# A change to a kernel

A Trainium2 kernel in Tile. Each change is traced through the code before it is run; then its result is given, and at the end why.

## The inputs

From the reference program:

~~~python
D_MODEL = 1024
BATCH = 1
SEQ = 512
DEPTH = 2
DEC_BATCH = 8
DEC_SEQ = 4
PAST_LEN = 1024
PAGE_SIZE = 128
N_A_LAYERS = DEPTH // 2
N_B_LAYERS = DEPTH - N_A_LAYERS
N_HEADS = 16
KV_HEADS = 4
GROUP = N_HEADS // KV_HEADS
HEAD_DIM = 64
CONV_W = 31
D_FF = -(-8 * D_MODEL // (3 * 256)) * 256
CMP_BLOCK = 32
SEL_BLOCK = 64
N_SEL = 16
WINDOW = 512
PHI_HIDDEN = 128
N_BUCKETS = 32
MAX_DISTANCE = 1024
Q_BLOCK = 128
EPS = 1e-6
NEG = -1e30
FORCE = 1e4
kernel_name = 'yoco_conformer_nsa_decoder_step'
~~~

The reference program's inputs, by name, type and shape:

~~~text
x_prompt: float32 [1, 512, 1024]
x_sample: float32 [8, 4, 1024]
c_prompt: float32 [1, 1024]
c_sample: float32 [8, 1024]
cache_kv_cmp: float32 [80, 128, 2, 4, 64]
cache_kv_sel: float32 [80, 128, 2, 4, 64]
cache_kv_win: float32 [8, 512, 2, 4, 64]
state_conv: float32 [1, 8, 30, 1024]
page_table: int32 [8, 8]
w_ada: float32 [2, 2, 1024, 3072]
b_ada: float32 [2, 2, 3072]
norm_g: float32 [2, 2, 1024]
w_pw1: float32 [1, 1024, 2048]
b_pw1: float32 [1, 2048]
w_dw: float32 [1, 31, 1024]
b_dw: float32 [1, 1024]
ln_g: float32 [1, 1024]
ln_b: float32 [1, 1024]
w_pw2: float32 [1, 1024, 1024]
b_pw2: float32 [1, 1024]
g_kv: float32 [1024]
w_kv: float32 [1024, 1536]
w_phi1: float32 [2, 2048, 128]
b_phi1: float32 [2, 128]
w_phi2: float32 [2, 128, 64]
b_phi2: float32 [2, 64]
pe_cmp: float32 [2, 32, 64]
w_qg: float32 [1, 1024, 1072]
w_o: float32 [1, 1024, 1024]
rel_table: float32 [32, 16]
w_gate: float32 [2, 1024, 2816]
w_up: float32 [2, 1024, 2816]
w_down: float32 [2, 2816, 1024]
final_g: float32 [1024]
~~~

## The kernel

This version passes the check below. Parts that the changes do not touch are left out, as marked.

~~~python
import numpy as np
import concourse.bass as bass
import concourse.tile as tile
from concourse import mybir
F32 = mybir.dt.float32
F32R = mybir.dt.float32r
I32 = mybir.dt.int32
AF = mybir.ActivationFunctionType
ALU = mybir.AluOpType
AX = mybir.AxisListType
P = 128
D = 1024
KT = D // P
SEQ = 512
NB = 8
DS = 4
NS = NB * DS
TOK = SEQ + NS
C0 = 256
C1 = TOK - C0
H = 16
G = 4
R = 4
HD = 64
CW = 31
# ... lines 26 to 30 left out
FMIN = -3.0e38
# ... lines 32 to 42 left out
def shape_constants():
# ... lines 44 to 77 left out
    line = np.zeros((33, RL + FL), f)
    line[:32] = (bucket_of(ld)[None, :] == np.arange(32)[:, None]) & (ld >= 0)[None, :]
    line[32] = ld < 0
    return names, {"c_nrev": nrev, "c_erow": np.ascontiguousarray(e.reshape(P, 4 * P)[:NS]), "c_small": small, "c_onehot": oh, "c_mask": mk, "c_line": line}
class Kernel:
    def __init__(self, tc, A, names, dump=None):
        self.tc, self.nc, self.A, self.names = tc, tc.nc, A, names
        self.dump_ = dump
# ... lines 86 to 92 stand in the diff
    def evac(self, out, in_):
        self.flip ^= 1
        if self.flip:
            self.s.copy(out, in_)
        else:
            self.v.tensor_copy(out, in_)
    def bank(self, name="t"):
        return self.pst.tile([P, 512], F32, name="t")
    def pair(self):
        return self.psg.tile([P, 2, 512], F32, name="g")
    def transpose(self, out, in_):
        n = in_.shape[0]
        self.te.transpose(out, in_, self.ident[:n, :n])
    def weights(self, src, ncols=P):
        raw = self.wp.tile([P, KT, P], F32, name="raw", bufs=4)
        hi = self.wp.tile([P, KT, P], F32R, name="whi", bufs=2)
        lo = self.wp.tile([P, KT, P], F32R, name="wlo", bufs=2)
        k = src.shape[1]
        if ncols < P:
            self.g.memset(raw[:, :k, :], 0.0)
        self.sy.dma_start(raw[:, :k, :ncols], src)
# ... lines 114 to 130 stand in the diff
        n = A["c_small"].shape[1]
        small = cp.tile([P, n], F32, name="c_small")
        self.s.dma_start(small, A["c_small"])
        for k, at, w in self.names:
            setattr(self, k, small[:, at:at + w])
        self.ones = cp.tile([P, P], F32, name="ones")
        self.v.memset(self.ones, 1.0)
        self.eps = cp.tile([P, 1], F32, name="eps")
        self.v.memset(self.eps, EPS)
        self.x = cp.tile([P, KT, TOK], F32, name="x")
        self.h_hi = cp.tile([P, KT, TOK], F32R, name="h_hi")
        self.h_lo = cp.tile([P, KT, TOK], F32R, name="h_lo")
# ... lines 143 to 172 left out
        pt = self.bank()
# ... lines 174 to 176 left out
        pt = self.bank()
# ... lines 178 to 180 left out
        pt = self.bank()
# ... lines 182 to 221 left out
                pr = sp.tile([P, 4, DS, CW - 1], F32, name="pr", bufs=2)
# ... lines 223 to 226 left out
    def ada_steps(self, m, part):
        src = self.A["w_ada"].rearrange("l i k n -> (l i) k n")[m]
        pa = self.bank()
        for k in range(KT):
            raw = self.wp.tile([P, KT, P], F32, name="raw", bufs=4)
# ... lines 232 to 240 left out
        pt = self.bank()
# ... lines 242 to 247 left out
        if part == 1:
            mm = self.mod[:, m, 1]
            self.v.tensor_scalar(mm, mm, 1.0, None, op0=ALU.add)
            self.v.tensor_tensor(out=mm, in0=mm, in1=self.norm_g[:, m].unsqueeze(2).broadcast_to([P, KT, 9]), op=ALU.mult)
        yield
    def ada(self, m, part):
        for _ in self.ada_steps(m, part):
            pass
    def add_square(self, acc, src, f):
# ... lines 257 to 288 stand in the diff
    def modulated(self, m, rstd):
        a, b = self.mod[:, m, 1], self.mod[:, m, 0]
        for f in range(KT):
            t = self.tp.tile([P, TOK], F32, name="ht", bufs=3)
            self.v.scalar_tensor_tensor(out=t[:, :SEQ], in0=self.x[:, f, :SEQ], scalar=a[:, f, 0:1], in1=rstd[:, :SEQ],
                                        op0=ALU.mult, op1=ALU.mult)
            self.s.activation(self.h_hi[:, f, :SEQ], t[:, :SEQ], AF.Identity, bias=b[:, f, 0:1])
# ... lines 296 to 307 left out
    def scaled_split(self, gvec, rstd):
        for f in range(KT):
            t = self.tp.tile([P, TOK], F32, name="ht", bufs=3)
            self.v.scalar_tensor_tensor(out=t, in0=self.x[:, f, :], scalar=gvec[:, f:f + 1], in1=rstd, op0=ALU.mult, op1=ALU.mult)
            self.s.copy(self.h_hi[:, f, :], t)
            self.v.tensor_tensor(out=self.h_lo[:, f, :], in0=t, in1=self.h_hi[:, f, :].bitcast(F32), op=ALU.subtract)
    def residual(self, m, f, pg):
# ... lines 315 to 321 stand in the diff
        self.v.tensor_tensor(out=self.x[:, f, SEQ:], in0=self.x[:, f, SEQ:], in1=t, op=ALU.add)
    def conv_layer(self, pool):
        A = self.A
        v, s, g = self.v, self.s, self.g
        y = pool.tile([P, KT, TOK], F32, name="y")
        ut = pool.tile([P, KT, CW - 1], F32, name="ut")
        un = pool.tile([P, KT, NB, 2 * DS - 1], F32, name="un")
        g.memset(un[:, :, :, :DS - 1], 0.0)
        wsrc = A["w_pw1"][0].rearrange("(k p) n -> p k n", p=P)
        ups = []
# ... lines 332 to 339 stand in the diff
            sg = self.tp.tile([P, TOK], F32, name="ht", bufs=3)
            s.activation(sg[:, :SEQ].rearrange("p (a n) -> p a n", a=2), pg[:, 0:2, :C0], AF.Sigmoid, bias=self.b_pw1[:, 8 + f:9 + f])
            s.activation(sg[:, SEQ:], pg[:, 1, C0:C1], AF.Sigmoid, bias=self.b_pw1[:, 8 + f:9 + f])
            v.scalar_tensor_tensor(out=up[:, CW - 1:].rearrange("p (a n) -> p a n", a=2), in0=pa[:, 0:2, :C0],
                                   scalar=self.b_pw1[:, f:f + 1], in1=sg[:, :SEQ].rearrange("p (a n) -> p a n", a=2),
                                   op0=ALU.add, op1=ALU.mult)
            v.scalar_tensor_tensor(out=un[:, f, :, DS - 1:], in0=pa[:, 1, C0:C1].rearrange("p (b t) -> p b t", t=DS),
# ... lines 347 to 351 left out
            pr = self.tp.tile([P, NB, DS, DS], F32, name="pr", bufs=1)
# ... lines 353 to 358 left out
        for i in range(0, len(dve), 2):
            ch = [(f, self.bank()) for f in dve[i:i + 2]]
            for j in range(CW):
                for f, ps in ch:
# ... lines 363 to 365 left out
                    else:
                        v.scalar_tensor_tensor(out=y[:, f, :SEQ] if j == CW - 1 else ps, in0=x, scalar=w, in1=ps,
                                               op0=ALU.mult, op1=ALU.add)
        for f in POOL_CONV:
                yp = y[:, f, :SEQ]
                s.activation(yp, ups[f][:, 0:SEQ], AF.Identity, scale=self.w_dw[:, 0, f:f + 1], bias=self.b_dw[:, f:f + 1])
                for j in range(1, CW):
# ... lines 373 to 379 stand in the diff
        cs = pool.tile([NS, D], F32, name="state", bufs=1)
        for f0 in range(0, KT, 4):
            pt = self.bank()
            for f in range(4):
                self.transpose(pt[:CW - 1, f * P:(f + 1) * P], ut[:, f0 + f])
            s.copy(cs[:CW - 1, f0 * P:(f0 + 4) * P], pt[:CW - 1, :])
# ... lines 386 to 398 left out
        return y, acc
    def layer_norm_out(self, pool, y, acc):
        A = self.A
        v, s, g = self.v, self.s, self.g
# ... lines 403 to 412 stand in the diff
        rstd = self.rsqrt_mean(acc2)
        for f in range(KT):
            z = self.tp.tile([P, TOK], F32, name="ht", bufs=3)
            v.tensor_tensor(out=z, in0=y[:, f], in1=rstd, op=ALU.mult)
            s.activation(z, z, AF.Silu, scale=self.ln_g[:, f:f + 1], bias=self.ln_b[:, f:f + 1])
            s.copy(self.h_hi[:, f], z)
            v.tensor_tensor(out=self.h_lo[:, f], in0=z, in1=self.h_hi[:, f].bitcast(F32), op=ALU.subtract)
        gate = self.mod[:, 0, 2]
        gb = self.tp.tile([P, KT, 9], F32, name="gb", bufs=1)
        v.tensor_tensor(out=gb, in0=gate, in1=self.b_pw2.unsqueeze(2).broadcast_to([P, KT, 9]), op=ALU.mult)
        for f in range(KT):
            g.tensor_scalar(self.x[:, f, :SEQ], self.x[:, f, :SEQ], gb[:, f, 0:1], None, op0=ALU.add)
# ... lines 425 to 433 stand in the diff
        between = iter(between)
        a_hi = pool.tile([P, KT, TOK], F32R, name="a_hi", bufs=1)
        a_lo = pool.tile([P, KT, TOK], F32R, name="a_lo", bufs=1)
        gs = A["w_gate"][l].rearrange("(k p) n -> p k n", p=P)
        us = A["w_up"][l].rearrange("(k p) n -> p k n", p=P)
        ds = A["w_down"][l].rearrange("(k p) n -> p k n", p=P)
        for lo, hi in ((0, 8), (8, 16), (16, FT)):
# ... lines 441 to 454 stand in the diff
                w = self.weights(ds[:, lo:hi, f * P:(f + 1) * P])
                self.residual(m, f, self.product(w, a_hi, a_lo, hi - lo))
                next(between, None)
                next(between, None)
        for _ in between:
            pass
    def compress_weights(self, pool):
        A = self.A
        with self.tc.issue_after(self.first_ada):
            self.compress_loads(pool)
        pt = self.bank()
# ... lines 466 to 468 left out
    def compress_loads(self, pool):
        A = self.A
# ... lines 471 to 473 left out
        cp = self.cp
# ... lines 475 to 479 left out
        self.b2k = cp.tile([P, 1], F32, name="b2k")
        b2 = A["b_phi2"][0].rearrange("(d o) -> d o", o=1)
        for d in range(2):
            self.sy.dma_start(self.b2k[d * HD:(d + 1) * HD], b2)
        self.b2v = cp.tile([P, HD], F32, name="b2v")
        self.sy.dma_start(self.b2v, A["b_phi2"][1].rearrange("(o d) -> o d", o=1).broadcast_to([P, HD]))
# ... lines 486 to 491 stand in the diff
            pid = self.nc.sync.value_load(self.ptab[0:1, k:k + 1], min_val=0, max_val=cache.shape[0] - 1)
        src = cache[(bass.ds(pid, 1),) + idx].rearrange("o q c -> (o q) c")
        if interleave:
            sv = src.rearrange("q (c x d) -> q c x d", c=2, d=HD)
            self.sy.dma_start(out[:, :, 0], sv[:, 0])
            self.page_dmas.append(self.sy.dma_start(out[:, :, 1], sv[:, 1]).ins)
        else:
            self.page_dmas.append(self.sy.dma_start(out, src).ins)
    def compress_cache(self, pool):
        A, v, s, g, te = self.A, self.v, self.s, self.g, self.te
        cache = A["cache_kv_cmp"].rearrange("n (q c) e g d -> n q (c e g d)", c=2)
        for b in range(NB):
# ... lines 504 to 507 left out
            for jp in range(4):
# ... lines 509 to 511 left out
                for e in range(2):
# ... lines 513 to 515 left out
                    dst = xts[e][:, :, :P].rearrange("p c (g j k) -> p j g k c", g=G, j=4)[:, jp]
# ... lines 517 to 546 left out
    def bias_tables(self, pool):
        A, v, s, g, te = self.A, self.v, self.s, self.g, self.te
# ... lines 549 to 573 left out
        for a in range(0, SK, 394):
            pt = self.bank()
            te.matmul(pt[:, :394], ts.rearrange("p b g t r -> p (b g t r)"), oh[:, a:a + 394], start=True, stop=False)
            te.matmul(pt[:, :394], self.trow[:4], mk[:, a:a + 394], start=False, stop=True)
            s.copy(bs[:, a:a + 394], pt[:, :394])
        g.dma_start(self.bs_d, bs)
        self.dump("bs", bs)
        self.dump("lsb", lsb)
    def queries(self, pool):
# ... lines 583 to 596 stand in the diff
                self.sy.dma_start(self.q_d[h], q.bitcast(F32))
                z = slice((gg % 2) * HD, (gg % 2) * HD + HD)
# ... lines 599 to 605 stand in the diff
            self.transpose(pt[:, q * 48:(q + 1) * 48], gf[:, q * P:(q + 1) * P])
        self.transpose(pt[:NS, 192:240], gf[:, SEQ:])
        v.tensor_copy(self.gates.rearrange("p q h -> p (q h)"), pt[:, :192])
        v.tensor_copy(self.gates_s, pt[:NS, 192:240])
        self.dump("gates", self.gates)
# ... lines 611 to 617 stand in the diff
        pa = self.bank()
        for k in range(KT):
            raw = self.wp.tile([P, KT, P], F32, name="raw", bufs=4)
            w = raw.rearrange("p a b -> p (a b)")
# ... lines 622 to 628 stand in the diff
            self.transpose(pt[:, gp * P:(gp + 1) * P], rows[:, gp * P:(gp + 1) * P])
        v.tensor_copy(self.ktn, pt[:, :256].rearrange("p (g b k n) -> p b g k n", g=2, b=2, k=2)[:, :, :, 0])
        ss, ws = A["sel_s"].rearrange("b t e g d -> (b t) e (g d)"), A["win_s"].rearrange("b t e g d -> b t e (g d)")
        for e in range(2):
            g.dma_start(ss[:, e], rows[e * 32:(e + 1) * 32])
            for b in range(NB):
                g.dma_start(ws[b, 512 - DS:, e], rows[64 + e * 32 + b * DS:64 + e * 32 + (b + 1) * DS])
        for br in range(2):
            g.dma_start(self.vtail[:, 32 + br * 4:36 + br * 4], rows[br * 64 + 32:br * 64 + 64])
    def keys_values(self, pool):
        A, v, s, g, te = self.A, self.v, self.s, self.g, self.te
        src = A["w_kv"].rearrange("(k p) n -> p k n", p=P)
        outs = (A["cmp_p"], A["sel_p"], A["win_p"])
        self.xtp = pool.tile([P, 2, 16, G, 16], F32, name="xtp")
        for br in (1, 2, 0):
            fms = []
            for q in range(4):
                e, gp = q // 2, q % 2
# ... lines 647 to 651 left out
                s.copy(fm[:, :SEQ].rearrange("p (a n) -> p a n", a=2), pk[:, 0:2, :C0])
                if not br:
                    s.copy(fm[:, SEQ:], pk[:, 1, C0:C1])
                if br and e == 0:
                    kh = pool.tile([P, SEQ], F32R, name="kh", bufs=2)
                    kl = pool.tile([P, SEQ], F32R, name="kl", bufs=2)
                    s.copy(kh, fm[:, :SEQ])
                    v.tensor_tensor(out=kl, in0=fm[:, :SEQ], in1=kh.bitcast(F32), op=ALU.subtract)
                    for i, kk in enumerate((kh, kl)):
                        dst = self.k_d[i, gp].rearrange("p (t b n) -> p t b n", t=4, b=2)[:, :, br - 1]
                        self.sy.dma_start(dst, kk.bitcast(F32).rearrange("p (t n) -> p t n", t=4))
                if br == 0:
                    for g2 in range(2):
                        for c2 in range(2):
                            src_ = fm[g2 * HD:(g2 + 1) * HD, :SEQ].rearrange("p (n c q) -> p c n q", c=16, q=2)[:, :, :, c2]
                            self.evac(self.xtp[c2 * HD:(c2 + 1) * HD, e, :, gp * 2 + g2], src_)
            po = outs[br].rearrange("o (t p) e g d -> p (o t) (e g d)", p=P)
            for t in range(0, 4, 2):
                pg = self.pair()
# ... lines 671 to 673 left out
                if br:
                    row = pool.tile([P, 2, 256], F32, name="row", bufs=3)
# ... lines 676 to 679 left out
                else:
                    for a in range(2):
                        row = pool.tile([P, 512], F32, name="row", bufs=3)
                        self.evac(row, pg[:, a])
                        g.dma_start(po[:, t + a], row)
            if br == 0:
# ... lines 686 to 688 left out
                row = pool.tile([P, 512], F32, name="row", bufs=3)
                self.evac(row[:NS], pt[:NS])
                g.dma_start(A["cmp_s"].rearrange("b t e g d -> (b t) (e g d)"), row[:NS])
    def compress_prompt(self, pool):
        v, s, g, te = self.v, self.s, self.g, self.te
        ph = self.bank()
        src = self.A["w_phi1"].rearrange("e (c p) h -> p e c h", p=P)
# ... lines 696 to 698 left out
                w = self.wp.tile([P, KT, P], F32, name="raw", bufs=4)
# ... lines 700 to 707 left out
        pt = self.bank()
# ... lines 709 to 714 left out
        po = self.bank()
# ... lines 716 to 718 left out
        for a in range(2):
            v.tensor_scalar(self.zk[:, :, a, a * 16:(a + 1) * 16], pv, self.b2k, None, op0=ALU.add)
        hr = pool.tile([P, 2, 2, R, 16], F32, name="hr", bufs=1)
        hv = hid[:, 1].rearrange("p (q g n) -> p q g n", q=2, g=2)
        for gp in range(2):
            v.tensor_copy(hr[:, gp], hv[:, gp].unsqueeze(2).broadcast_to([P, 2, R, 16]))
# ... lines 725 to 731 stand in the diff
        self.dump("zk", self.zk)
        self.dump("zv", self.zv)
    def key_steps(self, pool):
        A = self.A
        selc = A["cache_kv_sel"].rearrange("n t e g d -> n t (e g d)")
        winc = A["cache_kv_win"].rearrange("b (c p) e g d -> p b c (e g d)", p=P)
        for b in range(NB):
            for c in range(3):
# ... lines 740 to 748 left out
                for gp in range(2):
                    kt = pool.tile([P, 512], F32, name="ktr", bufs=3)
# ... lines 751 to 753 left out
    def decode_attention(self, pool):
        A, v, s, g, te = self.A, self.v, self.s, self.g, self.te
        bs = pool.tile([P, SK], F32, name="bs1")
        self.sy.dma_start(bs, self.bs_d)
        selc = A["cache_kv_sel"].rearrange("n t e g d -> n t (e g d)")
        winc = A["cache_kv_win"].rearrange("b (c p) e g d -> p b c (e g d)", p=P)
        for st in range(4):
# ... lines 761 to 768 left out
            mx = pool.tile([P, 8], F32, name="mx", bufs=2)
            sm = pool.tile([P, 4], F32, name="sm", bufs=2)
# ... lines 771 to 778 left out
            def reduce_max(k, out, in0, in1):
                v.tensor_tensor_reduce(out=out, in0=in0, in1=in1, scale=1.0, scalar=FMIN, op0=ALU.add, op1=ALU.max,
                                       accum_out=mx[:, k:k + 1])
# ... lines 782 to 795 left out
            lo = pool.tile([P, 1], F32, name="lo", bufs=2)
# ... lines 797 to 802 left out
            v.tensor_scalar(dr, self.iota, ix, NEG, op0=ALU.is_equal, op1=ALU.mult)
            def cached(chunk):
                ps = self.bank()
# ... lines 806 to 812 stand in the diff
                    for gp in range(2):
                        o = 32 * (2 * b + gp)
                        te.matmul(ps[o:o + 32, :], self.qz[:, bb[b], gp].rearrange("p g t r -> p (g t r)"), kts[2 * b + gp],
                                  start=True, stop=True)
                return ps
            def new(br):
                ps = self.bank()
# ... lines 820 to 848 left out
            po = self.bank()
            for c in range(4):
# ... lines 851 to 859 left out
                pT = pool.tile([P, 512], F32, name="pT", bufs=2)
                self.evac(pT[:n, :w * P], pt[:n, :w * P])
                for j in range(w):
# ... lines 863 to 869 stand in the diff
                        else:
                            vs = vt[:, b]
                        for gp in range(2):
                            o = 32 * (2 * b + gp)
# ... lines 874 to 880 stand in the diff
            pt = self.bank()
            self.transpose(pt[:, :P], od.rearrange("p d e -> p (d e)"))
            for rp in range(2):
                sl = slice(rp * HD, (rp + 1) * HD)
                src = pt[sl, :P].rearrange("p (b g t r q) -> p b t g r q", b=2, g=G, t=DS, r=2)[:, :, :, :, :, rp]
                for b in range(2):
                    for t in range(DS):
                        tok = bb[b] * DS + t
                        hi = self.os_hi[sl, :, tok].rearrange("p (g r) -> p g r", g=G)
                        lo = self.os_lo[sl, :, tok].rearrange("p (g r) -> p g r", g=G)
                        s.copy(hi, src[:, b, t])
                        v.tensor_tensor(out=lo, in0=src[:, b, t], in1=hi.bitcast(F32), op=ALU.subtract)
    def prompt_attention(self, pool):
        A, v, s, g, te = self.A, self.v, self.s, self.g, self.te
        lf, lr = self.line_f, self.line_r
# ... lines 896 to 902 stand in the diff
            for hh in range(8):
                o = lf.offset + (gp * 8 + hh) * FL + 1
                self.sy.dma_start(bc[hh * 16:(hh + 1) * 16], bass.AP(tensor=lf.tensor, offset=o, ap=[[32, 16], [1, SEQ]]))
            ps = self.bank()
# ... lines 907 to 932 left out
            for g2 in range(2):
                gg = gp * 2 + g2
                kh = pool.tile([P, 1024], F32R, name="kh2", bufs=2)
                kl = pool.tile([P, 1024], F32R, name="kl2", bufs=2)
                for d in range(2):
                    self.sy.dma_start(kh[d * HD:(d + 1) * HD].bitcast(F32), self.k_d[0, gp, g2 * HD:(g2 + 1) * HD])
                    self.sy.dma_start(kl[d * HD:(d + 1) * HD].bitcast(F32), self.k_d[1, gp, g2 * HD:(g2 + 1) * HD])
                for r in range(R):
                    w = pool.tile([P, SEQ], F32, name="w", bufs=6)
                    o = lr.offset + (gg * R + r) * P * RL + 127
                    self.sy.dma_start(w, bass.AP(tensor=lr.tensor, offset=o, ap=[[RL - 1, P], [1, SEQ]]))
                    wh[r] = w
                for qt in (3, 0, 2, 1):
                    nk = qt + 1
                    mx = pool.tile([P, R, 2], F32, name="mxp", bufs=2)
                    sm = pool.tile([P, R, 2], F32, name="smp", bufs=2)
                    pp = []
                    for r in range(R):
                        ps = self.pair().rearrange("p a n -> p (a n)")
                        q = qs[gg * R + r][:, qt * P:(qt + 1) * P]
                        for a in range(0, nk * 256, 512):
                            n = min(512, nk * 256 - a)
                            te.matmul(ps[:, a:a + n], q, kh[:, a:a + n], start=True, stop=False)
                            te.matmul(ps[:, a:a + n], q, kl[:, a:a + n], start=False, stop=True)
                        sv = ps.rearrange("p (t b n) -> p t b n", b=2, n=P)
                        row = []
                        for br in range(2):
# ... lines 960 to 966 stand in the diff
                            s.activation(pr[:, :nk * P], pr[:, :nk * P], AF.Exp, bias=mx[:, r, br:br + 1], scale=-1.0,
                                         accum_out=sm[:, r, br:br + 1])
                            row.append(pr)
                        pp.append(row)
                    v.reciprocal(sm, sm)
                    v.tensor_tensor(out=sm, in0=sm, in1=self.gates[:, qt].rearrange("p (h r) -> p h r", r=3)[:, gg * R:(gg + 1) * R, 1:3],
                                    op=ALU.mult)
                    for br in range(2):
                        for r in range(R):
                            v.tensor_scalar(pp[r][br][:, :nk * P], pp[r][br][:, :nk * P], sm[:, r, br:br + 1], None, op0=ALU.mult)
                    po = self.bank()
                    first = True
                    for br in range(2):
                        for t in range(nk):
                            pt = self.bank()
                            for i, r in enumerate((0, 2, 1, 3)):
                                self.transpose(pt[:, i * P:(i + 1) * P], pp[r][br][:, t * P:(t + 1) * P])
                            pT = pool.tile([P, 512], F32, name="pTp", bufs=3)
                            self.evac(pT, pt)
                            for rp in range(2):
                                te.matmul(po[rp * HD:(rp + 1) * HD, :256], self.vn[:, br, t, gg * HD:(gg + 1) * HD],
                                          pT[:, rp * 256:(rp + 1) * 256], start=first, stop=False)
                            first = False
                    for r2 in range(2):
                        for rp in range(2):
                            r = 2 * r2 + rp
                            te.matmul(po[rp * HD:(rp + 1) * HD, r2 * P:(r2 + 1) * P], self.zv[:, gp, g2 * R + r],
                                      pct[:, qt * P:(qt + 1) * P], start=False, stop=r2 == 1)
                    hi = self.h_hi[:, gg * 2:gg * 2 + 2, qt * P:(qt + 1) * P]
                    lo = self.h_lo[:, gg * 2:gg * 2 + 2, qt * P:(qt + 1) * P]
                    pv = po[:, :256].rearrange("p (a n) -> p a n", a=2)
                    s.copy(hi, pv)
                    v.tensor_tensor(out=lo, in0=pv, in1=hi.bitcast(F32), op=ALU.subtract)
    def final(self, pool):
        A, v, s, g = self.A, self.v, self.s, self.g
        rstd = self.rstd_of_x()
# ... lines 1003 to 1008 left out
        for q in range(5):
            n = P if q < 4 else NS
            o = pool.tile([P, D], F32, name="yo", bufs=2)
            for f0 in range(0, KT, 4):
# ... lines 1013 to 1015 left out
                self.evac(o[:n, f0 * P:(f0 + 4) * P], pt[:n])
                if q < 4:
                    self.sy.dma_start(yp[:, q, f0 * P:(f0 + 4) * P], o[:, f0 * P:(f0 + 4) * P])
            if q == 4:
                self.sy.dma_start(A["y_s"].rearrange("b t d -> (b t) d"), o[:NS])
    def run(self):
# ... lines 1022 to 1028 stand in the diff
             sbuf("weights") as self.wp:
            cp, dp = self.cp, self.dp
            self.line_f = dp.tile([H, FL], F32, name="line_f")
            self.line_r = dp.tile([H, P, RL], F32, name="line_r")
            self.q_d = dp.tile([H, P, SEQ], F32, name="q_d")
            self.k_d = dp.tile([2, 2, P, 1024], F32, name="k_d")
# ... lines 1035 to 1037 left out
            self.ptab = cp.tile([1, NB * 8], I32, name="ptab")
            self.g.dma_start(self.ptab, A["page_table"].rearrange("(o b) j -> o (b j)", o=1))
            self.cks = cp.tile([P, NB, 2, 32], F32, name="cks")
            with sbuf("t0", "right") as self.tp:
# ... lines 1042 to 1048 left out
                with sbuf("conv") as pool:
                    y, acc = self.conv_layer(pool)
# ... lines 1051 to 1058 left out
            with sbuf("t1", "right") as self.tp:
                self.modulated(1, self.rstd_of_x())
                with sbuf("bias") as pool2, sbuf("ffn0") as pool:
                    def between():
# ... lines 1063 to 1065 left out
                        for m in (2, 3):
                            for part in range(3):
                                for i, _ in enumerate(self.ada_steps(m, part)):
                                    if i % 2:
                                        next(keys, None)
# ... lines 1071 to 1077 stand in the diff
                self.zk = lp.tile([P, G, 2, 32], F32, name="zk")
                self.zv = lp.tile([P, 2, 8, HD], F32, name="zv")
                self.qz = lp.tile([P, NB, 2, 2, DS, R], F32, name="qz")
                self.ktn = lp.tile([P, 2, 2, NS], F32, name="ktn")
                self.gates = lp.tile([P, 4, 48], F32, name="gates")
                self.gates_s = lp.tile([NS, 48], F32, name="gates_s")
# ... lines 1084 to 1088 left out
                with sbuf("qkv") as pool:
                    with sbuf("t2", "right") as self.tp:
                        rstd = self.rstd_of_x()
# ... lines 1092 to 1103 left out
            self.dump("o", self.h_hi.bitcast(F32))
            with sbuf("t3", "right") as self.tp:
                wsrc = A["w_o"][0].rearrange("(k p) n -> p k n", p=P)
                for f in range(KT):
                    w = self.weights(wsrc[:, :, f * P:(f + 1) * P])
                    self.residual(2, f, self.product(w, self.h_hi, self.h_lo, KT))
# ... lines 1110 to 1116 stand in the diff
        "page_table", "w_ada", "b_ada", "norm_g", "w_pw1", "b_pw1", "w_dw", "b_dw", "ln_g", "ln_b", "w_pw2", "b_pw2",
        "g_kv", "w_kv", "w_phi1", "b_phi1", "w_phi2", "b_phi2", "pe_cmp", "w_qg", "w_o", "rel_table",
        "w_gate", "w_up", "w_down", "final_g"]
_OUTS = [("y_p", (1, SEQ, D)), ("y_s", (NB, DS, D)), ("cmp_p", (1, SEQ, 2, G, HD)), ("cmp_s", (NB, DS, 2, G, HD)),
         ("sel_p", (1, SEQ, 2, G, HD)), ("sel_s", (NB, DS, 2, G, HD)), ("win_p", (1, 512, 2, G, HD)),
         ("win_s", (NB, 512, 2, G, HD)), ("conv_p", (1, 1, CW - 1, D)), ("conv_s", (1, NB, CW - 1, D))]
# ... lines 1123 to 1127 left out
    arrays, A = {}, {}
# ... lines 1129 to 1131 left out
        A[k] = nc.dram_tensor(f"in_{k}_dram", a.shape, mybir.dt.from_np(a.dtype), kind="ExternalInput").ap()
    for k, a in consts.items():
        arrays[f"in_{k}_dram"] = a
        A[k] = nc.dram_tensor(f"in_{k}_dram", a.shape, mybir.dt.from_np(a.dtype), kind="ExternalInput").ap()
    for i, (k, shape) in enumerate(_OUTS):
        A[k] = nc.dram_tensor(f"out_{i}_dram", shape, F32, kind="ExternalOutput").ap()
# ... lines 1138 to 1141 left out
~~~

## The check

Each version is built for the chip and then run in the instruction-level simulator with its race detector on. The run must end, and the outputs must be finite and agree with the reference within bounds. A version can fail by a data race, a semaphore race, a deadlock, NaN or inf, wrong values, a read of memory that it has not written, or a refusal by the build. The simulator fills memory that was never written with NaN and refuses most reads of bytes that still belong to an earlier tile. Tile gives a tile its slot at its first write; tiles of one tag take their slots in the order in which the code first writes them, while other ready work may be reordered; a deadlock over slots is found when the kernel is built.

## Change 1, to the kernel above

~~~diff
--- before.py
+++ after.py
@@ -86,7 +86,7 @@
         nc = tc.nc
         self.v, self.s, self.g, self.te, self.sy = nc.vector, nc.scalar, nc.gpsimd, nc.tensor, nc.sync
         self.flip = 0
-        self.page_dmas = []
+        self.page_dmas, self.late_dmas = [], []
     def dump(self, name, ap):
         if self.dump_ and name in self.dump_:
             self.g.dma_start(self.dump_[name], ap)
@@ -114,17 +114,27 @@
         self.s.copy(hi[:, :k], raw[:, :k])
         self.v.tensor_tensor(out=lo[:, :k], in0=raw[:, :k], in1=hi[:, :k].bitcast(F32), op=ALU.subtract)
         return hi, lo
+    def products(self, ws, xhi, xlo, k, split=C0, tokens=TOK):
+        pgs = [self.pair() for _ in ws]
+        for i in range(k):
+            for (whi, wlo), pg in zip(ws, pgs):
+                for j, (a, b) in enumerate([(whi, xhi), (whi, xlo), (wlo, xhi)]):
+                    st, sp = i == 0 and j == 0, i == k - 1 and j == 2
+                    self.te.matmul(pg[:, 0, :split], a[:, i, :], b[:, i, :split], start=st, stop=sp)
+                    if tokens > split:
+                        self.te.matmul(pg[:, 1, :tokens - split], a[:, i, :], b[:, i, split:tokens], start=st, stop=sp)
+        return pgs
     def product(self, w, xhi, xlo, k, split=C0, tokens=TOK):
-        whi, wlo = w
-        pg = self.pair()
-        terms = [(whi, xhi), (whi, xlo), (wlo, xhi)]
-        for i in range(k):
-            for j, (a, b) in enumerate(terms):
-                st, sp = i == 0 and j == 0, i == k - 1 and j == 2
-                self.te.matmul(pg[:, 0, :split], a[:, i, :], b[:, i, :split], start=st, stop=sp)
-                if tokens > split:
-                    self.te.matmul(pg[:, 1, :tokens - split], a[:, i, :], b[:, i, split:tokens], start=st, stop=sp)
-        return pg
+        return self.products([w], xhi, xlo, k, split, tokens)[0]
+    def pairwise(self, tiles, weights, xhi, xlo, k, first, **kw):
+        tiles = list(tiles)
+        if first:
+            a, b = tiles[:2]
+            for t, pg in zip((a, b), self.products([weights(a), weights(b)], xhi, xlo, k, **kw)):
+                yield t, pg
+            tiles = tiles[2:]
+        for t in tiles:
+            yield t, self.product(weights(t), xhi, xlo, k, **kw)
     def setup(self, sp):
         nc, A, tc = self.nc, self.A, self.tc
         cp = self.cp
@@ -257,32 +267,20 @@
         if f == 0:
             self.s.activation(acc, src, AF.Square)
         else:
-            sq = self.tp.tile([P, TOK], F32, name="ht", bufs=3)
+            sq = self.np.tile([P, TOK], F32, name="sq", bufs=2)
             self.s.activation(sq, src, AF.Square)
             self.v.tensor_tensor(out=acc, in0=acc, in1=sq, op=ALU.add)
     def rsqrt_mean(self, acc):
-        starts = [0, 128, 256, 384, TOK - P]
-        ps = self.bank()
-        for i, a in enumerate(starts):
-            self.te.matmul(ps[:, i:i + 1], acc[:, a:a + P], self.ones[:, 0:1], start=True, stop=True)
-        rs = self.tp.tile([P, 5], F32, name="rs")
-        self.s.activation(rs, ps[:, :5], AF.Sqrt, scale=1.0 / D, bias=self.eps)
-        ri = self.tp.tile([P, 5], F32, name="ri")
-        self.v.reciprocal(ri, rs)
-        out = self.tp.tile([P, TOK], F32, name="rstd", bufs=1)
+        out = self.np.tile([P, TOK], F32, name="rstd", bufs=1)
         pb = self.pair()
-        for i, a in enumerate(starts):
-            dg = self.tp.tile([P, P], F32, name="dg", bufs=2)
-            self.v.tensor_scalar(dg, self.ident, ri[:, i:i + 1], None, op0=ALU.mult)
-            if i < 4:
-                self.te.matmul(pb[:, i // 2, (i % 2) * P:(i % 2) * P + P], self.ones, dg, start=True, stop=True)
-            else:
-                self.te.matmul(pb[:, 1, 256:288], self.ones, dg[:, P - NS:], start=True, stop=True)
-        self.s.copy(out[:, :C0], pb[:, 0, :C0])
-        self.v.tensor_copy(out[:, C0:], pb[:, 1, :C1])
+        for b, (lo, hi) in enumerate(((0, C0), (C0, TOK))):
+            self.te.matmul(pb[:, b, :hi - lo], self.ones, acc[:, lo:hi], start=True, stop=True)
+        for b, (lo, hi) in enumerate(((0, C0), (C0, TOK))):
+            self.s.activation(out[:, lo:hi], pb[:, b, :hi - lo], AF.Sqrt, scale=1.0 / D, bias=self.eps)
+            self.v.reciprocal(out[:, lo:hi], out[:, lo:hi])
         return out
     def rstd_of_x(self):
-        acc = self.tp.tile([P, TOK], F32, name="acc", bufs=1)
+        acc = self.np.tile([P, TOK], F32, name="acc", bufs=1)
         for f in range(KT):
             self.add_square(acc, self.x[:, f, :], f)
         return self.rsqrt_mean(acc)
@@ -315,7 +313,7 @@
         gate = self.mod[:, m, 2]
         xp = self.x[:, f, :SEQ].rearrange("p (a n) -> p a n", a=2)
         self.v.scalar_tensor_tensor(out=xp, in0=pg[:, 0:2, :C0], scalar=gate[:, f, 0:1], in1=xp, op0=ALU.mult, op1=ALU.add)
-        t = self.tp.tile([P, NS], F32, name="res_s", bufs=2)
+        t = self.np.tile([P, NS], F32, name="res_s", bufs=2)
         tv = t.rearrange("p (b t) -> p b t", t=DS)
         self.v.tensor_tensor(out=tv, in0=pg[:, 1, C0:C1].rearrange("p (b t) -> p b t", t=DS),
                              in1=gate[:, f, 1:9].unsqueeze(2).broadcast_to([P, NB, DS]), op=ALU.mult)
@@ -332,8 +330,11 @@
         for f in range(KT):
             wa = self.weights(wsrc[:, :, f * P:(f + 1) * P])
             wg = self.weights(wsrc[:, :, D + f * P:D + (f + 1) * P])
-            pg = self.product(wg, self.h_hi, self.h_lo, KT)
-            pa = self.product(wa, self.h_hi, self.h_lo, KT)
+            if f == 0:
+                pg, pa = self.products([wg, wa], self.h_hi, self.h_lo, KT)
+            else:
+                pg = self.product(wg, self.h_hi, self.h_lo, KT)
+                pa = self.product(wa, self.h_hi, self.h_lo, KT)
             up = pool.tile([P, CW - 1 + SEQ], F32, name="up", bufs=7)
             ups.append(up)
             g.memset(up[:, :CW - 1], 0.0)
@@ -373,7 +374,7 @@
                     pr = pool.tile([P, SEQ], F32, name="prod", bufs=3)
                     s.activation(pr, ups[f][:, j:j + SEQ], AF.Copy, scale=self.w_dw[:, j, f:f + 1])
                     g.tensor_tensor(out=yp, in0=yp, in1=pr, op=ALU.add)
-        acc = self.tp.tile([P, TOK], F32, name="acc", bufs=1)
+        acc = self.np.tile([P, TOK], F32, name="acc", bufs=1)
         v.tensor_tensor(out=acc, in0=y[:, 0], in1=y[:, 1], op=ALU.add)
         for f in range(2, KT):
             v.tensor_tensor(out=acc, in0=acc, in1=y[:, f], op=ALU.add)
@@ -403,10 +404,10 @@
         pm = self.pair()
         self.te.matmul(pm[:, 0, :C0], self.ones, acc[:, :C0], start=True, stop=True)
         self.te.matmul(pm[:, 1, :C1], self.ones, acc[:, C0:], start=True, stop=True)
-        mean = self.tp.tile([P, TOK], F32, name="rstd", bufs=1)
+        mean = self.np.tile([P, TOK], F32, name="rstd", bufs=1)
         s.mul(mean[:, :C0], pm[:, 0, :C0], 1.0 / D)
         s.mul(mean[:, C0:], pm[:, 1, :C1], 1.0 / D)
-        acc2 = self.tp.tile([P, TOK], F32, name="acc", bufs=1)
+        acc2 = self.np.tile([P, TOK], F32, name="acc", bufs=1)
         for f in range(KT):
             v.tensor_tensor(out=y[:, f], in0=y[:, f], in1=mean, op=ALU.subtract)
             self.add_square(acc2, y[:, f], f)
@@ -425,9 +426,8 @@
         xs = self.x[:, :, SEQ:].rearrange("p f (b t) -> p f b t", t=DS)
         g.tensor_tensor(out=xs, in0=xs, in1=gb[:, :, 1:9].unsqueeze(3).broadcast_to([P, KT, NB, DS]), op=ALU.add)
         wsrc = A["w_pw2"][0].rearrange("(k p) n -> p k n", p=P)
-        for f in range(KT):
-            w = self.weights(wsrc[:, :, f * P:(f + 1) * P])
-            self.residual(0, f, self.product(w, self.h_hi, self.h_lo, KT))
+        for f, pg in self.pairwise(range(KT), lambda f: self.weights(wsrc[:, :, f * P:(f + 1) * P]), self.h_hi, self.h_lo, KT, True):
+            self.residual(0, f, pg)
     def ffn(self, l, pool, between=()):
         A, v, s, g = self.A, self.v, self.s, self.g
         m = 2 * l + 1
@@ -441,14 +441,17 @@
             for j in range(lo, hi):
                 wg = self.weights(gs[:, :, j * P:(j + 1) * P])
                 wu = self.weights(us[:, :, j * P:(j + 1) * P])
-                pg = self.product(wg, self.h_hi, self.h_lo, KT, split=TOK // 2)
-                pu = self.product(wu, self.h_hi, self.h_lo, KT, split=TOK // 2)
+                if j == 0:
+                    pg, pu = self.products([wg, wu], self.h_hi, self.h_lo, KT, split=TOK // 2)
+                else:
+                    pg = self.product(wg, self.h_hi, self.h_lo, KT, split=TOK // 2)
+                    pu = self.product(wu, self.h_hi, self.h_lo, KT, split=TOK // 2)
                 sg = pool.tile([P, TOK], F32, name="sg", bufs=2)
                 s.activation(sg.rearrange("p (a n) -> p a n", a=2), pg[:, :, :TOK // 2], AF.Silu)
                 v.tensor_tensor(out=sg.rearrange("p (a n) -> p a n", a=2), in0=sg.rearrange("p (a n) -> p a n", a=2),
                                 in1=pu[:, :, :TOK // 2], op=ALU.mult)
                 s.copy(a_hi[:, j - lo], sg)
-                g.tensor_tensor(out=a_lo[:, j - lo], in0=sg, in1=a_hi[:, j - lo].bitcast(F32), op=ALU.subtract)
+                self.last_pool = g.tensor_tensor(out=a_lo[:, j - lo], in0=sg, in1=a_hi[:, j - lo].bitcast(F32), op=ALU.subtract).ins
                 next(between, None)
                 next(between, None)
             for f in range(KT):
@@ -486,6 +489,11 @@
         self.pe = pe = pool.tile([32, P], F32, name="pe")
         self.sy.dma_start(pe, A["pe_cmp"].rearrange("e (c q) d -> (e c) (q d)", q=2))
         self.bh = cp.tile([P, 2], F32, name="bh")
+    def load_page_late(self, out, cache, k, *idx):
+        n = len(self.late_dmas)
+        with self.tc.issue_after(self.late_dmas[n - 6] if n >= 6 else self.last_pool):
+            pid = self.g.value_load(self.ptab[0:1, k:k + 1], min_val=0, max_val=cache.shape[0] - 1)
+        self.late_dmas.append(self.g.dma_start(out, cache[(bass.ds(pid, 1),) + idx].rearrange("o q c -> (o q) c")).ins)
     def load_page(self, out, cache, k, *idx, interleave=False):
         n = len(self.page_dmas)
         with self.tc.issue_after(self.page_dmas[n - 6] if n >= 6 else self.first_ada):
@@ -583,14 +591,12 @@
         A, v, s, g, te = self.A, self.v, self.s, self.g, self.te
         src = A["w_qg"][0].rearrange("(k p) n -> p k n", p=P)
         v.memset(self.qz, 0.0)
-        for f in range(KT):
-            w = self.weights(src[:, :, f * P:(f + 1) * P])
-            pq = self.product(w, self.h_hi, self.h_lo, KT)
+        for f, pq in self.pairwise(range(KT), lambda f: self.weights(src[:, :, f * P:(f + 1) * P]), self.h_hi, self.h_lo, KT, True):
             for rp in range(2):
                 h = 2 * f + rp
                 gg, r = h // R, h % R
                 a, b = slice(rp * HD, rp * HD + HD), slice(HD - rp * HD, P - rp * HD)
-                q = pool.tile([P, SEQ], F32R, name="qst", bufs=3)
+                q = pool.tile([P, SEQ], F32R, name="qst", bufs=2)
                 s.mul(q[a].rearrange("p (c n) -> p c n", c=2), pq[a, 0:2, :C0], -HD ** -0.5)
                 v.scalar_tensor_tensor(out=q[b].rearrange("p (c n) -> p c n", c=2), in0=pq[a, 0:2, :C0], scalar=-HD ** -0.5,
                                        in1=q[a].bitcast(F32).rearrange("p (c n) -> p c n", c=2), op0=ALU.mult, op1=ALU.subtract)
@@ -599,7 +605,7 @@
                 s.mul(self.qz[z, :, gg // 2, gg % 2, :, r], pq[a, 1, C0:C1].rearrange("p (b t) -> p b t", t=DS), HD ** -0.5)
         w = self.weights(src[:, :, D:D + 48], ncols=48)
         pq = self.product(w, self.h_hi, self.h_lo, KT, split=TOK // 2)
-        gf = pool.tile([48, TOK], F32, name="gf", bufs=1)
+        gf = self.tp.tile([48, TOK], F32, name="gf", bufs=1)
         s.activation(gf.rearrange("p (c n) -> p c n", c=2), pq[:48, :, :TOK // 2], AF.Sigmoid)
         pt = self.bank()
         for q in range(4):
@@ -611,7 +617,7 @@
         self.dump("qz", self.qz)
     def decode_rows(self, pool, rstd):
         A, v, s, g, te = self.A, self.v, self.s, self.g, self.te
-        hs = pool.tile([P, KT, NS], F32, name="hs")
+        hs = self.tp.tile([P, KT, NS], F32, name="hs")
         bc = [P, KT, NS]
         g.tensor_tensor(out=hs, in0=self.x[:, :, SEQ:], in1=self.g_kv.unsqueeze(2).broadcast_to(bc), op=ALU.mult)
         g.tensor_tensor(out=hs, in0=hs, in1=rstd[:, SEQ:].unsqueeze(1).broadcast_to(bc), op=ALU.mult)
@@ -622,7 +628,7 @@
             self.sy.dma_start(w, A["w_kv"][k * P:(k + 1) * P, 512:1536])
             for j in range(4):
                 te.matmul(pa[32 * j:32 * j + 32, :256], hs[:, k, :], w[:, j * 256:(j + 1) * 256], start=k == 0, stop=k == KT - 1)
-        rows = pool.tile([P, 256], F32, name="rows")
+        rows = self.tp.tile([P, 256], F32, name="rows")
         s.copy(rows, pa[:, :256])
         pt = self.bank()
         for gp in range(2):
@@ -725,7 +731,7 @@
         for gp in range(2):
             po = self.bank()
             te.matmul(po[:, :HD], hr[:, gp].rearrange("p g r n -> p (g r n)"), self.w2v, start=True, stop=True)
-            vr = pool.tile([P, HD], F32, name="vr", bufs=2)
+            vr = pool.tile([P, HD], F32, name="vr", bufs=1)
             v.tensor_tensor(out=vr, in0=po[:, :HD], in1=self.b2v, op=ALU.add)
             v.tensor_tensor(out=self.zv[:, gp], in0=vr.unsqueeze(1).broadcast_to([P, 8, HD]),
                             in1=self.vmask.unsqueeze(2).broadcast_to([P, 8, HD]), op=ALU.mult)
@@ -806,7 +812,7 @@
                 kts = []
                 for b in range(2):
                     for gp in range(2):
-                        kt = pool.tile([P, 512], F32, name="kt", bufs=6)
+                        kt = pool.tile([P, 512], F32, name="kt", bufs=5)
                         self.sy.dma_start(kt, self.kt_d[bb[b], gp, :, chunk * 512:(chunk + 1) * 512])
                         kts.append(kt)
                 for b in range(2):
@@ -863,7 +869,7 @@
                     for b in range(2):
                         if c < 2:
                             vs = pool.tile([P, 256], F32, name="vs", bufs=6)
-                            self.load_page(vs, selc, bb[b] * 8 + c * 4 + j, slice(None), slice(256, 512))
+                            self.load_page_late(vs, selc, bb[b] * 8 + c * 4 + j, slice(None), slice(256, 512))
                         elif c == 2:
                             vs = pool.tile([P, 256], F32, name="vs", bufs=6)
                             self.sy.dma_start(vs, winc[:, bb[b], j, 256:512])
@@ -874,7 +880,7 @@
                             te.matmul(po[o:o + 32, :P], pT[:n, j * P + o:j * P + o + 32], vs[:n, gp * P:(gp + 1) * P],
                                       start=c == 0 and j == 0, stop=c == 3)
             od = pool.tile([P, 2, HD], F32, name="od", bufs=2)
-            t0 = pool.tile([P, HD], F32, name="t0", bufs=2)
+            t0 = pool.tile([P, HD], F32, name="t0", bufs=1)
             v.tensor_scalar(t0, po[:, 0:HD], self.gsel[:, 0:1], None, op0=ALU.mult)
             for d in range(2):
                 v.scalar_tensor_tensor(out=od[:, d], in0=po[:, HD:P], scalar=self.gsel[:, 1:2], in1=t0, op0=ALU.mult, op1=ALU.add)
@@ -896,7 +902,7 @@
         for gp in range(2):
             qs, wh = {}, {}
             for h in range(gp * 8, gp * 8 + 8):
-                q = pool.tile([P, SEQ], F32R, name="q", bufs=12)
+                q = pool.tile([P, SEQ], F32R, name="q", bufs=10)
                 self.sy.dma_start(q.bitcast(F32), self.q_d[h])
                 qs[h] = q
             bc = pool.tile([P, SEQ], F32, name="cw", bufs=2)
@@ -960,7 +966,7 @@
                             if qt > 1:
                                 pr = pool.tile([P, SEQ], F32, name="ppl", bufs=8)
                             else:
-                                pr = pool.tile([P, SEQ // 2], F32, name="pps", bufs=8)
+                                pr = pool.tile([P, SEQ // 2], F32, name="pps", bufs=6)
                             v.tensor_tensor_reduce(out=pr[:, :nk * P].rearrange("p (t n) -> p t n", n=P), in0=sv[:, :nk, br],
                                                    in1=wh[r][:, SEQ - nk * P:].rearrange("p (t n) -> p t n", n=P),
                                                    scale=1.0, scalar=-FMIN, op0=ALU.add, op1=ALU.min, accum_out=mx[:, r, br:br + 1])
@@ -1022,7 +1028,7 @@
         tc, A = self.tc, self.A
         def sbuf(name, side="left"):
             return tc.tile_pool(name=name, bufs=1, side=side, reuse_waits="tile")
-        with sbuf("const") as self.cp, \
+        with sbuf("const") as self.cp, sbuf("norm") as self.np, \
              tc.tile_pool(name="dram", bufs=1, space=bass.MemoryType.DRAM) as self.dp, \
              tc.tile_pool(name="psg", bufs=2, space=bass.MemoryType.PSUM) as self.psg, \
              tc.tile_pool(name="pst", bufs=4, space=bass.MemoryType.PSUM) as self.pst, \
@@ -1071,7 +1077,6 @@
                                     yield
                         for _ in keys:
                             yield
-                        self.g.dma_start(A["win_s"][:, :512 - DS], A["cache_kv_win"][:, DS:])
                     self.ffn(0, pool, between())
             self.dump("x2", self.x)
             with sbuf("late") as lp:
@@ -1110,7 +1115,13 @@
                 self.dump("x3", self.x)
                 self.modulated(3, self.rstd_of_x())
                 with sbuf("ffn1") as pool:
-                    self.ffn(1, pool)
+                    def window_rows():
+                        for b in range(NB):
+                            yield
+                            yield
+                            with tc.issue_after(self.last_pool):
+                                self.g.dma_start(A["win_s"][b, :512 - DS], A["cache_kv_win"][b, DS:])
+                    self.ffn(1, pool, window_rows())
                 with sbuf("out") as pool:
                     self.final(pool)
 _INS = ["x_prompt", "x_sample", "c_prompt", "c_sample", "cache_kv_cmp", "cache_kv_sel", "cache_kv_win", "state_conv",
~~~

### Trace

1. Hunks in order.
 - `self.late_dmas = []` is added beside `page_dmas`.
 - `products` and `pairwise` are added and `product` delegates to them; they touch tag `g` of `psg` (2 slots of 2 banks) and `whi`/`wlo` (2 each).
 - `add_square`, `rsqrt_mean`, `rstd_of_x`: the tiles `sq` (until now of tag `ht`), `rstd`, `acc` move to the new pool `self.np`; the sums are broadcast by a ones matmul, then Sqrt and reciprocal.
 - `residual`: `res_s` goes to `self.np`.
 - `conv_layer`: `products` for f == 0; `acc` goes to `self.np`.
 - `layer_norm_out`: `mean` and `acc2` go to `self.np`; the `w_pw2` loop uses `pairwise`.
 - `ffn`: `products` at j == 0, and `self.last_pool` is recorded.
 - `load_page_late`: page loads on the gpsimd queue.
 - `queries`: `pairwise`; `qst` 3 to 2; `gf` to `self.tp`.
 - `decode_rows`: `hs` and `rows` to `self.tp`.
 - `vr` 2 to 1, `kt` 6 to 5, `vs` loaded late, `t0` 2 to 1, `q` 12 to 10, `pps` 8 to 6.
 - `run`: pool `norm`; the `win_s` copy is split into 8 and moved to the second `ffn`.

2. `products`. With two weights, `pgs` holds two `g` tiles, 4 banks, which is all of `psg`. First writes come in order pg0, pg1 at i = 0. For each tile, bank 0 gets `:split` and bank 1 the rest, 256 + 288 or 272 + 272 fp32 columns, each within 512. Do two open groups clear one another's bits? The Trainium skill's PSUM page says a first matmul clears only its own 2 KiB bank; the four groups lie in four banks. At i = 7, j = 2 each stops. `weights` is called twice beforehand, filling the two `whi` and two `wlo` slots; a third call comes only after both products are issued. It closes.

3. `pairwise`. Trip 1 yields tile 0 and trip 2 tile 1, both computed already; the body of `residual` and the printed part of the loop body in `queries` take no `g` tile. Tile 2 takes the slot freed by tile 0's readers, which precede it in the code. The lambda uses its own argument, so no index is stale. Closed by `tiles = tiles[2:]`.

4. `rsqrt_mean`. `self.ones` is [128, 128], so `pb[:, b, :hi - lo]` holds the column sum on every partition: 256 columns in bank 0, 288 in bank 1. `activation(..., AF.Sqrt, scale=1.0 / D, bias=self.eps)` gives sqrt(mean + eps), and `reciprocal` inverts in place on VectorE in SBUF, the route the ScalarE page recommends. The operands are fp32 and the write is to SBUF. Is every column of `out` written? 0:256 and 256:544 cover TOK. Values agree with the removed code, whose `rs`, `ri` and `dg` have no other printed reader.

5. Single-slot tags in `np`. In `layer_norm_out`, `mean` (tag `rstd`) is last read by the subtract at f = 7, before `rsqrt_mean(acc2)` writes the next `rstd`. `acc` is read by the two `pm` matmuls before `acc2` is first written. `rstd` in the later phases has one tile at a time in the printed lines. No circular wait here.

6. `last_pool` and the late loads. `ffn(0)` sets `last_pool` on a gpsimd `tensor_tensor`; decode comes after that, so the name exists. The edge is on the gpsimd engine, and `self.g.value_load` is there too. For n = 0 to 5 the predecessor is `last_pool`; for n = 6 it is `late_dmas[0]`, already issued. `vs` has 6 slots, and each jp-like trip uses two, read by matmuls in the same trip. It closes.

7. `window_rows`. `ffn` calls `next` twice per j and twice per f, more often than the 16 yields need, so all 8 copies are emitted before the final drain `for _ in between`. They write rows 0 to 507 of `win_s[b]`; `decode_rows` writes `512 - DS:`, rows 508 to 511. Disjoint.

8. Smaller slot counts, each against the tiles live at once. `qst` at 2: each head's tile is written, sent by `self.sy.dma_start(self.q_d[h], ...)` and read within its trip; one live. `vr` and `t0` at 1: their readers follow before the next write. `kt` at 5: four per `cached(chunk)`, all read by that chunk's matmuls. `q` at 10: eight per gp, so for gp = 1 two start at once and the rest wait on gp = 0 readers, which come earlier in the code. These close.

9. `pps` at 6. Question: how many are live together for qt = 0 and qt = 1? The loop is `for r in range(R)` with `for br in range(2)` inside, one `pr` per pass: 4 × 2 = 8 tiles. `row.append(pr)` and `pp.append(row)` keep all of them, and they are read later: `v.tensor_scalar(pp[r][br][:, :nk * P], ...)` and the transposes of `pp[r][br]`, both after the r loop.
 Run for qt = 0 (second trip of `(3, 0, 2, 1)`): r = 0 takes slots 0 and 1, r = 1 takes 2 and 3, r = 2 takes 4 and 5. At r = 3, br = 0 the `tensor_tensor_reduce` is the first write of tile 7 and needs a slot, but all six are held, slot 0 by `pp[0][0]`. That tile, like the other five, is released only after its `tensor_scalar` by `sm[:, r, br:br + 1]` and its transpose.

10. Can those readers run earlier? `v.reciprocal(sm, sm)` reads all of `sm`, which includes `accum_out=sm[:, 3, 0:1]` from the Exp of tile 7. Chain: first write of tile 7 waits for release of one of the six, say tile 1; that waits for the scale of `pp[0][0]`; that waits for the reciprocal; that waits for the Exp of tile 7; that waits for the first write of tile 7. A cycle. No reordering removes it, since each link is a data or slot dependency. `ppl` stays at 8 for qt = 3 and 2, so qt = 3 gets through.

11. Space. `norm` adds 2176 + 2176 + 4352 + 256 = 8960 bytes for the whole run, against reductions such as 4096 (`q`) and 2048 (`pps`) in prompt attention. The totals rest on tiles in left-out lines and cannot be formed; a refusal for space stays possible but unshown.

12. Weighing. The `pps` cycle is certain on every schedule: 8 tiles held at once in 6 slots, with the releases behind a reciprocal over the sums of all 8. Slot allocation happens when the kernel is built, so the build should report it. Nothing else printed fails. Forecast: a deadlock over slots of `pps` at qt = 0, r = 3, br = 0.

Verdict before the run: it deadlocks (chance of passing: 2 in 100).

### Result

The version deadlocked.

~~~text
DeadlockException: Deadlock detected!
Tile whi_15038 (needed by I-15041, InstTensorCopy from kernel.py::114) is waiting for a slot of tag 'whi' (without tag= or offset=, a tile's tag is its name) of pool 'weights' (bufs=2); all of that tag's slots are held by whi_14920, whi_14979.
Tile raw_15273 (needed by I-15276, InstDMACopy from kernel.py::113) is waiting for a slot of tag 'raw' (without tag= or offset=, a tile's tag is its name) of pool 'weights' (bufs=4); all of that tag's slots are held by raw_15037, raw_15096, raw_15155, raw_15214.
Tile w_13576 (needed by I-13577, InstDMACopy from kernel.py::949) is waiting for a slot of tag 'w' (without tag= or offset=, a tile's tag is its name) of pool 'pro' (bufs=6); all of that tag's slots are held by w_13142, w_13144, w_13146, w_13148, w_13572, w_13574.
Tile kh2_14054 (needed by I-14056, InstDMACopy from kernel.py::944) is waiting for a slot of tag 'kh2' (without tag= or offset=, a tile's tag is its name) of pool 'pro' (bufs=2); all of that tag's slots are held by kh2_13136, kh2_13566.
Tile kl2_14055 (needed by I-14057, InstDMACopy from kernel.py::945) is waiting for a slot of tag 'kl2' (without tag= or offset=, a tile's tag is its name) of pool 'pro' (bufs=2); all of that tag's slots are held by kl2_13137, kl2_13567.
Tile pps_13317 (needed by I-13318, InstCustomDveAnt from kernel.py::970) is waiting for a slot of tag 'pps' (without tag= or offset=, a tile's tag is its name) of pool 'pro' (bufs=6); all of that tag's slots are held by pps_13290, pps_13293, pps_13299, pps_13302, pps_13308, pps_13311.
Tile g_13486 (needed by I-13487, InstMatmult from kernel.py::961) is waiting for a slot of tag 'g' (without tag= or offset=, a tile's tag is its name) of pool 'psg' (bufs=2); all of that tag's slots are held by g_13314, g_13477.
[cut]
~~~

## Trying a fix

Steps 9 and 10 found this fault. In the message pps_13317 waits with bufs=6 while pps_13290, 13293, 13299, 13302, 13308 and 13311 hold the slots: the seventh of eight tiles at r = 3, br = 0. As long as the reciprocal reads all of sm, which forbids earlier releases, the repair must supply eight slots.

~~~diff
--- before.py
+++ after.py
@@ -967,5 +967,5 @@
                                 pr = pool.tile([P, SEQ], F32, name="ppl", bufs=8)
                             else:
-                                pr = pool.tile([P, SEQ // 2], F32, name="pps", bufs=6)
+                                pr = pool.tile([P, SEQ // 2], F32, name="pps", bufs=8)
                             v.tensor_tensor_reduce(out=pr[:, :nk * P].rearrange("p (t n) -> p t n", n=P), in0=sv[:, :nk, br],
                                                    in1=wh[r][:, SEQ - nk * P:].rearrange("p (t n) -> p t n", n=P),
~~~

Eight slots hold the 4 × 2 tiles of one qt, so every Exp can finish and the reciprocal can release them. The other waits printed fit backlog behind this one. The added slots cost 2 × 1024 = 2048 bytes per partition beside the 8960 bytes of norm; whether prompt attention has that room rests on left-out lines. A race among the late loads or window copies may also have been hidden, since the deadlock came at build. Chance of passing: 66 in 100.

The patched version was refused by the build.

~~~text
ValueError: Not enough space for pool "pro" with 84.25 kb per partition, max_allocated=0 in MemoryType.SB. There was 83 kb per partition left
  Pool allocated at kernel.py:1107
  line 1150, in kernel: Kernel(tc, A, names).run()
  line 1031, in run: with sbuf("const") as self.cp, sbuf("norm") as self.np, \
~~~

### A second try, on top of the first

The first try's cause stands, but its patch fell short on space: the build refuses pool pro at 84.25 kb where 83 kb is left, before any schedule is shown. The two extra pps slots cost 2 × 1 kb, so with six the pool took 82.25 kb and fitted. Printed tags come to q 20, cw 4, kh2 8, kl2 8, w 12, ppl 16, pps 8 and pTp 6, or 82 kb; the rest is mxp, smp and likely tiles in left-out lines. A repair that keeps the reciprocal over all of sm must free 1.25 kb and still supply eight slots for these tiles, here by leaving pps at 8. One q slot gives 2 kb. The dictionary qs keeps eight q tiles per gp, so a ninth slot is still spare. The change was already cutting q, while ppl, like pps, needs all eight.

~~~diff
--- before.py
+++ after.py
@@ -903,5 +903,5 @@
             qs, wh = {}, {}
             for h in range(gp * 8, gp * 8 + 8):
-                q = pool.tile([P, SEQ], F32R, name="q", bufs=10)
+                q = pool.tile([P, SEQ], F32R, name="q", bufs=9)
                 self.sy.dma_start(q.bitcast(F32), self.q_d[h])
                 qs[h] = q
~~~

Pool pro falls to 82.25 kb, the size that the deadlocked build had accepted, and pps keeps its eight slots. For gp = 1 one q tile can start at once and the others wait for gp = 0 readers, all earlier in the code and independent of them. The remaining risk is a fault that both refusals hid: a cycle or race around the late loads or the window copies, or values. Chance of passing: 83 in 100.

The patched version passed the check.

The run confirms that eight `pps` slots remove the cycle and that one `q` slot fewer makes room, for the check; the patched version was not run on a chip. The patch cures the fault. It gives up the change's cut of `pps` and one slot for loading the next gp's `q` tiles early. What fills the rest of the pool rests, as the try says, partly on left-out lines.

## Why change 1 failed

The deciding rule comes from the code and the message: a tag's slots must cover the tiles held until an operation that needs all of them. Before the change `bufs=8` was exactly the eight tiles of one query tile.

The second refusal follows another rule, which its message gives: the slots of all tags of a pool, taken together, must fit the space left per partition. Where they do not fit, the slots that one tag must keep have to be paid for elsewhere, for example by a tag with slots to spare.

On a chip. The build stops while the instructions are being ordered, so no program exists and nothing reaches a chip.

The trace in hindsight. The forecast was right, and steps 9 and 10 decided it. Step 11 left the space total open. The first try's run filled in much of it: with eight `pps` slots the pool was 1.25 kb too large, so the cut of `pps` had been making room as well as closing the cycle. Step 4 holds for the reciprocal taken alone, for which the Trainium skill's ScalarE page names VectorE; for a reciprocal square root that page puts the reciprocal before the Sqrt, and the code has them the other way round. This had no part in the fault. The patched version keeps the rest of the change, apart from one further `q` slot, and passed, so no second fault over slots, races or values showed behind the cycle.

To carry over. When a change lowers the `bufs` of a tag, count the tiles of that tag that cannot be released until an operation has results from all of them; fewer slots than that count closes a cycle at build time. Before giving slots back, add up the pool's space, and find any shortfall elsewhere, for example in a tag that has slots to spare.
